# A change to a kernel

A Trainium2 kernel in Tile. Each change is traced through the code before it is run; then its result is given, and at the end why.

## The inputs

From the reference program:

~~~python
D_MODEL = 1024
BATCH = 1
SEQ = 1024
DEPTH = 1
N_MEM = 256
D_MIX = D_MODEL
ML_HEADS = 4
ML_DH = D_MIX // 2 // ML_HEADS
ML_W = ML_HEADS * ML_DH
ML_CHUNK = 64
CONV_W = 4
FX_HEADS = 8
FX_DH = (D_MIX - ML_W) // FX_HEADS
FX_W = FX_HEADS * FX_DH
Q_BLOCK = 128
X_HEADS = 4
X_DH = D_MODEL // X_HEADS
D_FF = 4 * D_MODEL
EPS = 1e-6
IN_SIZES = (2 * ML_W, ML_W, ML_W, ML_HEADS, ML_HEADS, FX_W, FX_W, FX_W, FX_HEADS)
IN_COLS = 4 * ML_W + 2 * ML_HEADS + 3 * FX_W + FX_HEADS
kernel_name = "hymba_mlstm_fox_hybrid"
_drawn_inputs = setup_inputs
def setup_inputs(seed: int = 0) -> dict:
    key = jax.random.key(seed)
    ks = jax.random.split(key, 24)
    f32 = jnp.float32
    def w(k, shape, fan_in):
        return jax.random.normal(k, shape, f32) * (fan_in ** -0.5)
    def gain(k, shape):
        return 1.0 + 0.1 * jax.random.normal(k, shape, f32)
    def small(k, shape):
        return 0.01 * jax.random.normal(k, shape, f32)
    return {
        "x": jax.random.normal(ks[0], (BATCH, SEQ, D_MODEL), f32),
        "mem": jax.random.normal(ks[1], (BATCH, N_MEM, D_MODEL), f32),
        "ln1": gain(ks[2], (DEPTH, D_MODEL)),
        "w_in": w(ks[3], (DEPTH, D_MODEL, IN_COLS), D_MODEL),
        "ml_conv_w": w(ks[4], (DEPTH, CONV_W, 2 * ML_W), CONV_W),
        "ml_conv_b": small(ks[5], (DEPTH, 2 * ML_W)),
        "ml_b_i": small(ks[6], (DEPTH, ML_HEADS)),
        "ml_b_f": 3.0 + 0.1 * jax.random.normal(ks[7], (DEPTH, ML_HEADS), f32),
        "ml_norm": gain(ks[8], (DEPTH, ML_W)),
        "fx_b_f": 3.0 + 0.1 * jax.random.normal(ks[9], (DEPTH, FX_HEADS), f32),
        "w_out": w(ks[10], (DEPTH, D_MIX, D_MODEL), D_MIX),
        "ln_x": gain(ks[11], (DEPTH, D_MODEL)),
        "ln_mem": gain(ks[12], (DEPTH, D_MODEL)),
        "w_xq": w(ks[13], (DEPTH, D_MODEL, D_MODEL), D_MODEL),
        "w_xkv": w(ks[14], (DEPTH, D_MODEL, 2 * D_MODEL), D_MODEL),
        "w_xo": w(ks[15], (DEPTH, D_MODEL, D_MODEL), D_MODEL),
        "ln2": gain(ks[16], (DEPTH, D_MODEL)),
        "w_ff1": w(ks[17], (DEPTH, D_MODEL, D_FF), D_MODEL),
        "w_ff2": w(ks[18], (DEPTH, D_FF, D_MODEL), D_FF),
        "ln_f": gain(ks[19], (D_MODEL,)),
    }
def setup_inputs(seed=0):
    import zlib
    import numpy as np
    out = dict(_drawn_inputs(seed))
    spreads = {}
    factors = {'ml_conv_b': 8.0,
     'ml_b_i': 64.0,
     'ml_b_f': 30.192,
     'fx_b_f': 31.696,
     'ln_x': 5.23,
     'ln_mem': 3.704}
    for name, (base, spread) in spreads.items():
        noise = np.random.default_rng([zlib.crc32(name.encode()), seed]).standard_normal(out[name].shape)
        drawn = base * np.exp(spread * noise) if base else spread * noise
        out[name] = __import__('jax').numpy.asarray(drawn.astype(out[name].dtype))
    for name, factor in factors.items():
        out[name] = (out[name] * factor).astype(out[name].dtype)
    return out
~~~

## The kernel

This version passes the check below. Parts that the changes do not touch are left out, as marked.

~~~python
from contextlib import ExitStack
import numpy as np
import concourse.bass as bass
import concourse.tile as tile
from concourse import mybir
from concourse._compat import with_exitstack
F32 = mybir.dt.float32
F32R = mybir.dt.float32r
AF = mybir.ActivationFunctionType
ALU = mybir.AluOpType
PSUM = bass.MemoryType.PSUM
DRAM = bass.MemoryType.DRAM
P = 128
T = 1024
TH = 512
D = 1024
KT = D // P
NM = 256
MLH = 4
FXH = 8
FXD = 64
XH = 4
# ... lines 23 to 25 left out
def log1p_poly(degree=11):
# ... lines 27 to 29 left out
    c = np.polynomial.chebyshev.Chebyshev.fit(x, np.log1p(x) / x, degree - 1, domain=[0, 1])
    return [float(v) for v in c.convert(kind=np.polynomial.Polynomial).coef[::-1]]
@with_exitstack
def hybrid_layer(ctx: ExitStack, tc: tile.TileContext, a: dict, out: bass.AP):
    nc = tc.nc
    v, s, g = nc.vector, nc.scalar, nc.gpsimd
    pool = ctx.enter_context(tc.tile_pool(name="sb", bufs=1))
    psum = ctx.enter_context(tc.tile_pool(name="ps", bufs=1, space=PSUM))
    dram = ctx.enter_context(tc.tile_pool(name="dr", bufs=1, space=DRAM))
    count = [0]
    def name(tag):
        count[0] += 1
        return f"{tag}_{count[0]}"
    def sb(tag, shape, bufs, dt=F32):
# ... lines 44 to 50 stand in the diff
    def z4():
# ... lines 52 to 74 stand in the diff
    causal = const("causal", [P, P], BF16)
    g.memset(causal, 0.0)
    g.affine_select(out=causal, in_=causal, pattern=[[-1, P]], compare_op=ALU.is_ge, fill=-BIG, base=0, channel_multiplier=1)
    half = const("half", [P, 8])
    g.memset(half, -0.5)
    vec = const("vec", [P, a["vec"].shape[1]])
    def split(hi, lo, src, scale=None):
        if scale is None:
            s.activation(hi, src, AF.Copy)
            v.tensor_tensor(out=lo, in0=src, in1=hi.bitcast(F32), op=ALU.subtract)
        else:
            s.activation(hi, src, AF.Copy, scale=scale)
            v.scalar_tensor_tensor(out=lo, in0=src, scalar=scale, in1=hi.bitcast(F32), op0=ALU.mult, op1=ALU.subtract)
    def weights(src):
        raw = sb("wr", [P, 1024], 2)
        load(raw, src)
        hi = sb("wh", [P, 1024], 3, F32R)
        lo = sb("wl", [P, 1024], 3, F32R)
        split(hi, lo, raw)
        return hi, lo
    def mm3(ps, w, x, first, last):
        nc.tensor.matmul(ps, w[1], x[0], start=first, stop=False)
        nc.tensor.matmul(ps, w[0], x[1], start=False, stop=False)
        nc.tensor.matmul(ps, w[0], x[0], start=False, stop=last)
    def both(pair, f):
        return f(pair[0]), f(pair[1])
    def rsqrt_cols(out_, sums, scale, n):
        var = col("var", n)
        v.tensor_scalar(out=var, in0=sums, scalar1=scale, scalar2=EPS, op0=ALU.mult, op1=ALU.add)
        y = col("y", n)
        g.tensor_tensor(out=y, in0=var, in1=half[:, :n], op=ALU.pow)
        t = col("t", n)
        v.tensor_tensor(out=t, in0=y, in1=y, op=ALU.mult)
        v.tensor_tensor(out=t, in0=t, in1=var, op=ALU.mult)
        v.tensor_scalar(out=t, in0=t, scalar1=-0.5, scalar2=1.5, op0=ALU.mult, op1=ALU.add)
        v.tensor_tensor(out=out_, in0=y, in1=t, op=ALU.mult)
    def spread(ps, cols, n):
        for t in range(n):
# ... lines 113 to 144 stand in the diff
    VEC = {}
    at = 0
    for n_, w_ in (("ln1", 8), ("ln_x", 8), ("ln_mem", 8), ("ln2", 8), ("ln_f", 8), ("conv_w", 32), ("conv_b", 8), ("ml_norm", 4), ("b_i", 1), ("b_f", 1)):
        VEC[n_] = at
        at += w_
# ... lines 150 to 201 stand in the diff
        n_ = src.stop - src.start
        split(wg[:, :, dst : dst + n_], wg[:, :, dst + 32 : dst + 32 + n_], wg_raw[:, :, src])
    lf = w4((GW, T))
    ii = w4((GW, T))
    for hf in range(2):
        ps = mm()
        for k in range(KT):
            for p_ in (1, 0):
# ... lines 210 to 218 stand in the diff
    poly = log1p_poly()
    q = w4((GW, T))
    v.tensor_scalar(out=q, in0=e, scalar1=poly[0], scalar2=poly[1], op0=ALU.mult, op1=ALU.add)
    v.tensor_tensor(out=q, in0=q, in1=e, op=ALU.mult)
    for c in poly[2:]:
        v.scalar_tensor_tensor(out=q, in0=q, scalar=c, in1=e, op0=ALU.add, op1=ALU.mult)
    v.scalar_tensor_tensor(out=lf, in0=lf, scalar=0.0, in1=q, op0=ALU.min, op1=ALU.subtract)
    on = w4((GW, T))
    g.memset(on, 1.0)
    cum = e
    v.tensor_tensor_scan(out=cum, data0=on, data1=lf, initial=0.0, op0=ALU.mult, op1=ALU.add)
# ... lines 230 to 232 left out
    v.tensor_tensor_scan(out=run[0:MLH], data0=rel[0:MLH], data1=rel[0:MLH], initial=0.0, op0=ALU.max, op1=ALU.max)
    top = lf
    v.tensor_tensor(out=top[0:MLH], in0=cum[0:MLH], in1=run[0:MLH], op=ALU.add)
    neg = on
    v.tensor_scalar(out=neg[0:MLH], in0=run[0:MLH], scalar1=-1.0, scalar2=None, op0=ALU.mult)
    rows = dram.tile([MLH, T], F32, name="rows")
    load(rows, neg[0:MLH])
# ... lines 240 to 246 stand in the diff
    decay = dram.tile([2, 2, GW, T], F32, name="decay")
    cut = (w4(dt=F32R)[:GW], w4(dt=F32R)[:GW])
    for sign in range(2):
        split(cut[0], cut[1], cum, 1.0 - 2.0 * sign)
        for p_ in range(2):
            load(decay[sign, p_], cut[p_].bitcast(F32))
    def token_major(w_src, sink):
        for c in range(2):
            ws = [both(weights(w_src[c, i]), lambda t: t.rearrange("p (k c) -> p k c", k=4)) for i in range(2)]
            for t in range(8):
                hf, tt = divmod(t, 4)
                ps = mm()[:, 0:256]
                for k in range(KT):
                    x = both(h[hf], lambda z: z[:, k, tt * P : (tt + 1) * P])
                    mm3(ps, x, both(ws[k // 4], lambda z: z[:, k % 4]), k == 0, k == KT - 1)
                sink(t, c, ps)
    def conv_silu(n, hi, lo):
        w = weights(a["w_in"][n])
# ... lines 265 to 271 stand in the diff
        for j in range(1, 4):
            v.scalar_tensor_tensor(out=y, in0=z[:, j : j + T], scalar=vec[:, cw + j : cw + j + 1], in1=y, op0=ALU.mult, op1=ALU.add)
        t = z[:, 0:T]
        s.activation(t, y, AF.Tanh, scale=0.5)
        v.scalar_tensor_tensor(out=y, in0=t, scalar=1.0, in1=y, op0=ALU.add, op1=ALU.mult)
        split(hi, lo, y, 0.5)
# ... lines 278 to 284 stand in the diff
        dens = col("dens", 8)
        sqs = col("sqs", 8)
        for hf in range(2):
            nmb = w2("a")
            load(nmb, rows[hd : hd + 1, hf * TH : hf * TH + TH].broadcast_to([P, TH]))
            num = ov_()
            acc = w2("b")
            last = 4 * hf + 3
# ... lines 293 to 299 stand in the diff
                s.activation(wt[:, c0:], nmb[:, c0:], AF.Exp, bias=gcol[:, j, hd : hd + 1])
                if j >= 4 * hf:
                    n_ = d0 * P + P - c0
                    g.affine_select(out=wt[:, c0 : c0 + n_], in_=wt[:, c0 : c0 + n_], pattern=[[1, n_]], compare_op=ALU.is_ge, fill=0.0, base=c0 - d0 * P, channel_multiplier=-1)
                v.scalar_tensor_tensor(out=wt[:, c0:], in0=sp[:, c0:], scalar=float(P) ** -0.5, in1=wt[:, c0:], op0=ALU.mult, op1=ALU.mult)
                wh, wl = w2("d", dt=F32R), w2("e", dt=F32R)
                split(wh[:, c0:], wl[:, c0:], wt[:, c0:])
                if j:
                    g.tensor_tensor(out=acc[:, c0:], in0=wt[:, c0:], in1=acc[:, c0:], op=ALU.add)
# ... lines 309 to 315 stand in the diff
            sum_cols(ps[:, 4:8], sq, 4)
            s.activation(dens[:, 4 * hf : 4 * hf + 4], ps[:, 0:4], AF.Abs)
            v.tensor_copy(sqs[:, 4 * hf : 4 * hf + 4], ps[:, 4:8])
            nums.append(nsb)
        v.tensor_tensor(out=dens, in0=dens, in1=emc[:, :, hd], op=ALU.max)
        rd = col("rd", 8)
        v.reciprocal(rd, dens)
        v.tensor_tensor(out=sqs, in0=sqs, in1=rd, op=ALU.mult)
        v.tensor_tensor(out=sqs, in0=sqs, in1=rd, op=ALU.mult)
# ... lines 325 to 331 stand in the diff
            v.scalar_tensor_tensor(out=y, in0=og[:, hf * TH : hf * TH + TH], scalar=1.0, in1=y, op0=ALU.add, op1=ALU.mult)
            yh, yl = w2("y", dt=F32R), y.bitcast(F32R)
            split(yh, yl, y, 0.5)
            load(mix[hf, 0, :, hd], yh.bitcast(F32))
            load(mix[hf, 1, :, hd], yl.bitcast(F32))
    fqk = dram.tile([2, 2, 4, P, T], F32, name="fqk")
# ... lines 338 to 351 stand in the diff
        k = (w4(dt=F32R), w4(dt=F32R))
        conv_silu(hd, *q)
# ... lines 354 to 362 stand in the diff
        if hd < MLH - 1:
            ready = ml_project(hd + 1)
        else:
            token_major(a["w_fv"], fv_sink)
        fx_project(0, hd)
        fx_project(1, hd)
    fv = []
    for t in range(8):
        o = w4(dt=F32R)
        load(o.bitcast(F32), fvd[t].rearrange("p a b -> p (a b)"))
        fv.append(o.rearrange("p (h c) -> p h c", h=FXH))
    stacks = []
    for _ in range(2):
        t = act().rearrange("p a b -> p (a b)").rearrange("p (i c) -> p i c", i=4)
        g.memset(t[0:FXD, 2:4].bitcast(F32), 0.0)
        g.memset(t[32:34, 2].bitcast(F32), 1.0)
        g.memset(t[0:2, 3].bitcast(F32), 1.0)
        stacks.append(t)
    def fx_load(hd):
        n, e = divmod(hd, 2)
        hs = stacks[hd % 2]
        rng = slice(e * FXD, e * FXD + FXD)
        lo_, up = slice(0, FXD), slice(FXD, P)
        for rows_, i, which, part in ((lo_, 0, 0, 0), (up, 0, 0, 1), (lo_, 1, 1, 0), (up, 1, 1, 0), (up, 2, 0, 0), (up, 3, 1, 1)):
# ... lines 387 to 495 stand in the diff
        load(kx.bitcast(F32), kxd[hd].rearrange("p e k c -> p (e k c)"))
        load(vx.bitcast(F32), vxd[hd].rearrange("p e m c -> p (e m c)"))
# ... lines 498 to 533 stand in the diff
            for m in range(2):
                mm3(ov, both(vx_parts, lambda z: z[:, m, kk * P : (kk + 1) * P]), pts[m], m == 0, m == 1)
            split(oh[:, n], ol[:, n], ov)
    os_ = []
    for hf in range(2):
        oh, ol = act(), act()
# ... lines 540 to 546 stand in the diff
            for _, _, ps in proj(weights(a["w_xo"][n]), os_, 1, order=[(hf, 0)]):
# ... lines 548 to 559 stand in the diff
        ws = {}
        order = [(n, hf) for n in range(4) for hf in range(2)]
        if b == 0:
            order = [(n, hf) for hf in range(2) for n in range(3)] + order[6:]
        for n, hf in order:
            if n not in ws:
# ... lines 566 to 578 stand in the diff
                at = n // 2
                w = both(weights(a["w_ff2"][b, at]), lambda t: t.rearrange("p (k c) -> p k c", k=4))
            ps = mm()
# ... lines 582 to 591 stand in the diff
            v.scalar_tensor_tensor(out=y, in0=x2[hf][:, k], scalar=vec[:, VEC["ln_f"] + k : VEC["ln_f"] + k + 1], in1=rb, op0=ALU.mult, op1=ALU.mult)
            load(out[:, k, hf * TH : hf * TH + TH], y)
def _layout(i):
    f = lambda n: np.asarray(i[n])
    fm = lambda x: np.ascontiguousarray(x.T.reshape(8, 128, -1).transpose(1, 0, 2))
    vc = lambda x: x.reshape(-1, 128).T
    w_in = f("w_in")[0]
# ... lines 599 to 606 stand in the diff
        + [f("ml_conv_w")[0].reshape(4, 8, 128).transpose(2, 1, 0).reshape(128, 32)]
        + [vc(f("ml_conv_b")[0]), vc(f("ml_norm")[0]), pad(f("ml_b_i")[0]), pad(np.concatenate([f("ml_b_f")[0], f("fx_b_f")[0]]))],
        axis=1,
    )
    xkv = f("w_xkv")[0]
    return {
        "x": fm(f("x")[0]),
        "mem": fm(f("mem")[0]),
# ... lines 615 to 626 stand in the diff
    }
def kernel(**inputs):
    import concourse.bacc as _bacc
    from concourse.bass_utils import run_bass_kernel_spmd as _run
    arrays = _layout(inputs)
    nc = _bacc.Bacc("TRN2", target_bir_lowering=False, num_devices=1)
    aps = {n: nc.dram_tensor(n, x.shape, mybir.dt.from_np(x.dtype), kind="ExternalInput").ap() for n, x in arrays.items()}
    out = nc.dram_tensor("out", [P, KT, T], F32, kind="ExternalOutput").ap()
# ... lines 635 to 638 left out
    return np.ascontiguousarray(y.transpose(2, 1, 0)).reshape(1, T, D)
~~~

## The check

Each version is built for the chip and then run in the instruction-level simulator with its race detector on. The run must end, and the outputs must be finite and agree with the reference within bounds. A version can fail by a data race, a semaphore race, a deadlock, NaN or inf, wrong values, a read of memory that it has not written, or a refusal by the build. The simulator fills memory that was never written with NaN and refuses most reads of bytes that still belong to an earlier tile. Tile gives a tile its slot at its first write; tiles of one tag take their slots in the order in which the code first writes them, while other ready work may be reordered; a deadlock over slots is found when the kernel is built.

## Change 1, to the kernel above

~~~diff
--- before.py
+++ after.py
@@ -44,7 +44,7 @@
         return pool.tile(shape, dt, tag=tag, name=name(tag), bufs=bufs)
     def act(dt=F32R):
         return sb("act", [P, 8, TH], 6, dt)
-    BUFS = dict(a=2, b=2, c=2, d=2, e=2, f=2, g=1, p=2, y=1)
+    BUFS = dict(a=1, b=2, c=2, d=2, e=2, f=2, p=2, y=1)
     def w4(shape=(P, 1024), dt=F32):
         t = sb("w4", [P, 1024], 9, dt)[: shape[0]]
         return t.rearrange("p (a b) -> p a b", b=shape[2]) if len(shape) == 3 else t
@@ -52,23 +52,30 @@
         return sb("z4", [P, T + 3], 2)
     def w2(tag, n=512, dt=F32, p=P):
         return sb("r_" + tag, [P, 512], BUFS[tag], dt)[:p, :n]
-    def col(tag, n=1, bufs=4):
+    def col(tag, n=1, bufs=3):
         return sb("c_" + tag, [P, 8], bufs)[:, :n]
+    def ps_tile(tag, bufs, width=512):
+        return psum.tile([P, width], F32, tag=tag, name=name(tag), bufs=bufs)
     def sc():
-        return psum.tile([P, 512], F32, tag="sc", name=name("sc"), bufs=3)
+        return ps_tile("sc", 2, 1024)
     def tp():
-        return psum.tile([P, 512], F32, tag="tp", name=name("tp"), bufs=2)
+        return ps_tile("tp", 2)
+    def ov_():
+        return ps_tile("ov", 1)
+    turn = [0]
+    banks = ["mm", "tp", "tp"]
     def mm():
-        return psum.tile([P, 512], F32, tag="mm", name=name("mm"), bufs=2)
-    def ov_():
-        return psum.tile([P, 512], F32, tag="ov", name=name("ov"), bufs=1)
+        turn[0] += 1
+        tag = banks[turn[0] % len(banks)]
+        return ps_tile(tag, 1 if tag == "mm" else 2)
     def const(n, shape, dt=F32):
         return pool.tile(shape, dt, tag=n, name=n, bufs=1)
     load = nc.sync.dma_start
-    ones = const("ones", [P, P])
+    ones = const("ones", [P, 1])
     g.memset(ones, 1.0)
     ident = const("ident", [P, P])
-    g.affine_select(out=ident, in_=ones, pattern=[[-1, P]], compare_op=ALU.is_equal, fill=0.0, base=0, channel_multiplier=1)
+    g.memset(ident, 1.0)
+    g.affine_select(out=ident, in_=ident, pattern=[[-1, P]], compare_op=ALU.is_equal, fill=0.0, base=0, channel_multiplier=1)
     BF16 = mybir.dt.bfloat16
     identb = const("identb", [P, P], BF16)
     v.tensor_copy(identb, ident)
@@ -113,32 +120,39 @@
             nc.tensor.matmul(ps[:, t * P : (t + 1) * P], cols[:, t : t + 1].broadcast_to([P, P]), ident, start=True, stop=True)
     def sum_cols(ps, src, n):
         for t in range(n):
-            nc.tensor.matmul(ps[:, t : t + 1], src[:, t * P : (t + 1) * P], ones[:, 0:1], start=True, stop=True)
-    def norm_spread(x, n=TH):
-        acc = w2("b", n)
+            nc.tensor.matmul(ps[:, t : t + 1], src[:, t * P : (t + 1) * P], ones, start=True, stop=True)
+    def square_sum(acc, x, first):
+        sq = acc if first else w2("c")
+        s.activation(sq, x, AF.Square)
+        if not first:
+            v.tensor_tensor(out=acc, in0=sq, in1=acc, op=ALU.add)
+    def rsqrt_row(acc, r, nt, parts=1):
+        ps = ov_()
+        for t in range(nt):
+            for e in range(parts):
+                at = (e * nt + t) * P
+                nc.tensor.matmul(ps[:, t : t + 1], acc[:, at : at + P], ones, start=e == 0, stop=e == parts - 1)
+        rsqrt_cols(r, ps[:, :nt], 1.0 / D, nt)
+        rb = ov_()
+        spread(rb, r, nt)
+        return rb[:, : nt * P]
+    def norm_spread(x):
+        acc = w2("b")
         for k in range(KT):
-            sq = acc if k == 0 else w2("c", n)
-            s.activation(sq, x[:, k], AF.Square)
-            if k:
-                v.tensor_tensor(out=acc, in0=sq, in1=acc, op=ALU.add)
-        nt = n // P
-        ps = tp()
-        sum_cols(ps, acc, nt)
-        r = col("r", nt)
-        rsqrt_cols(r, ps[:, :nt], 1.0 / D, nt)
-        rb = tp()
-        spread(rb, r, nt)
-        return rb
-    def norm_split(x, gain, hi, lo, n=TH):
-        rb = norm_spread(x, n)
+            square_sum(acc, x[:, k], k == 0)
+        return rsqrt_row(acc, col("r", 4), 4)
+    def norm_split(x, gain, hi, lo):
+        rb = norm_spread(x)
         for k in range(KT):
-            h = w2("f", n)
-            v.scalar_tensor_tensor(out=h, in0=x[:, k], scalar=vec[:, gain + k : gain + k + 1], in1=rb[:, :n], op0=ALU.mult, op1=ALU.mult)
+            h = w2("f")
+            v.scalar_tensor_tensor(out=h, in0=x[:, k], scalar=vec[:, gain + k : gain + k + 1], in1=rb, op0=ALU.mult, op1=ALU.mult)
             split(hi[:, k], lo[:, k], h)
-    def proj(w, x, tiles, kn=KT, order=None):
+    row = const("row", [P, T])
+    rcol = const("rcol", [P, 8])
+    def proj(w, x, tiles, kn=KT, order=None, into=None):
         wv = both(w, lambda t: t.rearrange("p (k c) -> p k c", k=kn))
         for half, n in order or [(hf, n) for n in range(tiles) for hf in range(2)]:
-            ps = mm()
+            ps = mm() if into is None else into
             for k in range(kn):
                 mm3(ps, both(wv, lambda t: t[:, k, n * P : (n + 1) * P]), both(x[half], lambda t: t[:, k]), k == 0, k == kn - 1)
             yield n, half, ps
@@ -150,52 +164,58 @@
     load(vec, a["vec"])
     kxd = dram.tile([XH, P, 2, 2, NM], F32, name="kxd")
     vxd = dram.tile([XH, P, 2, 2, NM], F32, name="vxd")
-    def mem_norm():
-        xm = act(F32).rearrange("p a b -> p (a b)")[:, : KT * NM].rearrange("p (k c) -> p k c", k=KT)
-        load(xm, a["mem"])
-        hm = act().rearrange("p a b -> p (a b)").rearrange("p (e k c) -> p e k c", e=2, k=KT)
-        norm_split(xm, VEC["ln_mem"], hm[:, 0], hm[:, 1], NM)
-        return hm
+    hmd = dram.tile([P, 2, KT, NM], F32, name="hmd")
+    row_m = const("row_m", [P, NM])
+    rcol_m = const("rcol_m", [P, 2])
+    def mem_prepare():
+        acc = w2("b")
+        for i in range(KT // 2):
+            raw = w2("f")
+            load(raw.rearrange("p (k c) -> p k c", k=2), a["mem"][:, 2 * i : 2 * i + 2])
+            square_sum(acc, raw, i == 0)
+            hi = w2("p", dt=F32R)
+            for e in range(2):
+                c = slice(e * NM, e * NM + NM)
+                gain = vec[:, VEC["ln_mem"] + 2 * i + e :][:, 0:1]
+                split(hi[:, c], raw[:, c].bitcast(F32R), raw[:, c], gain)
+            for p_, t in enumerate((hi.bitcast(F32), raw)):
+                load(hmd[:, p_, 2 * i : 2 * i + 2], t.rearrange("p (k c) -> p k c", k=2))
+        s.activation(row_m, rsqrt_row(acc, rcol_m, 2, 2), AF.Copy)
     def mem_keys(hm, n):
         w = both(weights(a["w_xk"][n]), lambda t: t.rearrange("p (k c) -> p k c", k=KT))
         ps = mm()
         for k in range(KT):
             mm3(ps[:, :NM], both(w, lambda t: t[:, k]), (hm[:, 0, k], hm[:, 1, k]), k == 0, k == KT - 1)
-        hi, lo = w2("p", NM, F32R), w2("p", NM, F32R)
-        split(hi, lo, ps[:, :NM])
+        lo = w2("p", NM)
+        v.tensor_tensor(out=lo, in0=ps[:, :NM], in1=row_m, op=ALU.mult)
+        hi = w2("p", NM, F32R)
+        split(hi, lo.bitcast(F32R), lo)
         load(kxd[n // 2, :, 0, n % 2], hi.bitcast(F32))
-        load(kxd[n // 2, :, 1, n % 2], lo.bitcast(F32))
-    def mem_values(hm, c):
-        pss = [mm(), mm()]
-        for i in range(4):
-            w = both(weights(a["w_xv"][c, i]), lambda t: t.rearrange("p (k c) -> p k c", k=2))
-            for t in range(2):
-                for k in range(2 * i, 2 * i + 2):
-                    x = (hm[:, 0, k, t * P : (t + 1) * P], hm[:, 1, k, t * P : (t + 1) * P])
-                    mm3(pss[t], x, both(w, lambda z: z[:, k % 2]), k == 0, k == KT - 1)
+        load(kxd[n // 2, :, 1, n % 2], lo)
+    def mem_values(hm, hd):
+        ws = [both(weights(a["w_xv"][hd, i]), lambda t: t.rearrange("p (k c) -> p k c", k=4)) for i in range(2)]
         for t in range(2):
-            ps = pss[t]
-            hi, lo = w2("p", dt=F32R), w2("p", dt=F32R)
-            split(hi, lo, ps)
-            for e in range(2):
-                load(vxd[2 * c + e, :, 0, t], hi[:, e * NM : (e + 1) * NM].bitcast(F32))
-                load(vxd[2 * c + e, :, 1, t], lo[:, e * NM : (e + 1) * NM].bitcast(F32))
-    hm = mem_norm()
+            ps = mm()[:, :NM]
+            for k in range(KT):
+                x = (hm[:, 0, k, t * P : (t + 1) * P], hm[:, 1, k, t * P : (t + 1) * P])
+                mm3(ps, x, both(ws[k // 4], lambda z: z[:, k % 4]), k == 0, k == KT - 1)
+            o = w2("p", dt=F32R).rearrange("p (e c) -> p e c", e=2)
+            split(o[:, 0], o[:, 1], ps, rcol_m[:, t : t + 1])
+            load(vxd[hd, :, :, t], o.bitcast(F32))
+    wg_raw = z4()[:, : KT * 16].rearrange("p (k c) -> p k c", k=KT)
+    load(wg_raw, a["w_gate"])
     xs = [act(F32), act(F32)]
     h = [(act(), act()), (act(), act())]
-    for k in range(KT):
-        load(xs[0][:, k], a["x"][:, k, 0:TH])
-    for k in range(0, KT, 4):
-        load(xs[1][:, k : k + 4], a["x"][:, k : k + 4, TH:])
     for hf in range(2):
-        norm_split(xs[hf], VEC["ln1"], *h[hf])
-    for n in range(8):
-        mem_keys(hm, n)
-    for n in range(2):
-        mem_values(hm, n)
+        for k in range(KT):
+            load(xs[hf][:, k], a["x"][:, k, hf * TH : hf * TH + TH])
+    for hf in range(2):
+        acc = w2("b")
+        for k in range(KT):
+            split(h[hf][0][:, k], h[hf][1][:, k], xs[hf][:, k], vec[:, VEC["ln1"] + k :][:, 0:1])
+            square_sum(acc, xs[hf][:, k], k == 0)
+        s.activation(row[:, hf * TH : hf * TH + TH], rsqrt_row(acc, rcol[:, 4 * hf : 4 * hf + 4], 4), AF.Copy)
     GW = 12
-    wg_raw = z4()[:, : KT * 16].rearrange("p (k c) -> p k c", k=KT)
-    load(wg_raw, a["w_gate"])
     wg = w4((P, KT, P), F32R)
     g.memset(wg.bitcast(F32), 0.0)
     for src, dst in ((slice(0, 4), 0), (slice(4, 16), 64)):
@@ -210,9 +230,11 @@
                 nc.tensor.matmul(ps, wg[:, k], h[hf][p_][:, k], start=k == 0 and p_ == 1, stop=k == KT - 1 and p_ == 0)
         sl = slice(hf * TH, hf * TH + TH)
         for dst, q, b in ((ii, 0, "b_i"), (lf, 64, "b_f")):
-            t = w2("g", TH, p=GW)
+            t = w2("c", p=GW)
             s.activation(t, ps[q + 32 : q + 32 + GW], AF.Copy)
-            v.scalar_tensor_tensor(out=dst[:, sl], in0=ps[q : q + GW], scalar=vec[0:GW, VEC[b] : VEC[b] + 1], in1=t, op0=ALU.add, op1=ALU.add)
+            v.tensor_tensor(out=t, in0=ps[q : q + GW], in1=t, op=ALU.add)
+            v.tensor_tensor(out=t, in0=t, in1=row[:GW, sl], op=ALU.mult)
+            v.tensor_scalar(out=dst[:, sl], in0=t, scalar1=vec[0:GW, VEC[b] : VEC[b] + 1], scalar2=None, op0=ALU.add)
     e = w4((GW, T))
     s.activation(e, lf, AF.Abs)
     s.activation(e, e, AF.Exp, scale=-1.0)
@@ -240,7 +262,7 @@
     gcol = const("gcol", [P, 8, MLH])
     emc = const("emc", [P, 8, MLH])
     for dst, src in ((gcol, rel), (emc, top)):
-        tps = tp()
+        tps = ov_()
         for j in range(8):
             nc.tensor.transpose(tps[:, j * MLH : (j + 1) * MLH], src[0:MLH, j * P : (j + 1) * P], ident[:MLH, :MLH])
         s.activation(dst.rearrange("p a b -> p (a b)"), tps[:, : 8 * MLH], AF.Copy if dst is gcol else AF.Exp, scale=1.0 if dst is gcol else -1.0)
@@ -265,7 +287,7 @@
         z = z4()
         g.memset(z[:, 0:3], 0.0)
         for _, hf, ps in proj(w, h, 1):
-            s.activation(z[:, 3 + hf * TH : 3 + hf * TH + TH], ps, AF.Copy)
+            v.tensor_tensor(out=z[:, 3 + hf * TH : 3 + hf * TH + TH], in0=ps, in1=row[:, hf * TH : hf * TH + TH], op=ALU.mult)
         y = z4()[:, :T]
         cw = VEC["conv_w"] + 4 * n
         v.tensor_scalar(out=y, in0=z[:, 0:T], scalar1=vec[:, cw : cw + 1], scalar2=vec[:, VEC["conv_b"] + n : VEC["conv_b"] + n + 1], op0=ALU.mult, op1=ALU.add)
@@ -278,7 +300,7 @@
     mix = dram.tile([2, 2, P, KT, TH], F32, name="mix")
     mv = (act(), act())
     def mv_sink(t, c, ps):
-        split(mv[0][:, t, c * 256 : c * 256 + 256], mv[1][:, t, c * 256 : c * 256 + 256], ps)
+        split(mv[0][:, t, c * 256 : c * 256 + 256], mv[1][:, t, c * 256 : c * 256 + 256], ps, rcol[:, t : t + 1])
     def ml_head(hd, q, k, og):
         fac = col("fac", 8)
         nums = []
@@ -293,7 +315,9 @@
             for j in range(last + 1):
                 d0 = max(0, j - 4 * hf)
                 c0 = min(d0 * P, 256)
-                sp = sc()
+                if j % 2 == 0:
+                    spp = sc()
+                sp = spp[:, j % 2 * 512 : j % 2 * 512 + 512]
                 ks = both(k, lambda z: z[:, j * P : (j + 1) * P])
                 mm3(sp[:, c0:], ks, both(q, lambda z: z[:, hf * TH + c0 : hf * TH + TH]), True, True)
                 wt = acc if j == 0 else w2("c")
@@ -309,7 +333,7 @@
                 mm3(num[:, c0:], both(mv, lambda z: z[:, j, hd * P : (hd + 1) * P]), (wh[:, c0:], wl[:, c0:]), j == 0, j == last)
             nsb = w2("f")
             s.activation(nsb, num, AF.Copy)
-            sq = w2("g")
+            sq = w2("c")
             s.activation(sq, num, AF.Square)
             ps = sc()
             sum_cols(ps[:, 0:4], acc, 4)
@@ -325,7 +349,7 @@
         rsqrt_cols(fac, sqs, 1.0 / P, 8)
         v.tensor_tensor(out=fac, in0=fac, in1=rd, op=ALU.mult)
         for hf in range(2):
-            fb = sc()
+            fb = sc()[:, :TH]
             spread(fb, fac[:, 4 * hf : 4 * hf + 4], 4)
             y = nums[hf]
             v.scalar_tensor_tensor(out=y, in0=y, scalar=vec[:, VEC["ml_norm"] + hd : VEC["ml_norm"] + hd + 1], in1=fb, op0=ALU.mult, op1=ALU.mult)
@@ -338,14 +362,16 @@
     def fx_project(which, n):
         w = weights(a["w_in"][12 + 4 * which + n])
         for _, hf, ps in proj(w, h, 1):
-            hi, lo = w2("p", dt=F32R), w2("p", dt=F32R)
-            split(hi, lo, ps, FXD ** -0.5 if which == 0 else None)
+            lo = w2("p")
+            v.scalar_tensor_tensor(out=lo, in0=ps, scalar=1.0 if which else FXD ** -0.5, in1=row[:, hf * TH : hf * TH + TH], op0=ALU.mult, op1=ALU.mult)
+            hi = w2("p", dt=F32R)
+            split(hi, lo.bitcast(F32R), lo)
             load(fqk[which, 0, n, :, hf * TH : hf * TH + TH], hi.bitcast(F32))
-            load(fqk[which, 1, n, :, hf * TH : hf * TH + TH], lo.bitcast(F32))
+            load(fqk[which, 1, n, :, hf * TH : hf * TH + TH], lo)
     fvd = dram.tile([8, P, 2, 512], F32, name="fvd")
     def fv_sink(t, c, ps):
         o = w2("p", dt=F32R).rearrange("p (h c) -> p h c", h=4)
-        split(o[:, :, 0:FXD], o[:, :, FXD:], ps.rearrange("p (h c) -> p h c", h=4))
+        split(o[:, :, 0:FXD], o[:, :, FXD:], ps.rearrange("p (h c) -> p h c", h=4), rcol[:, t : t + 1])
         load(fvd[t, :, c], o.rearrange("p h c -> p (h c)").bitcast(F32))
     def ml_project(hd):
         q = (w4(dt=F32R), w4(dt=F32R))
@@ -354,9 +380,12 @@
         conv_silu(MLH + hd, *k)
         og = w4()
         for _, hf, ps in proj(weights(a["w_in"][8 + hd]), h, 1):
-            s.activation(og[:, hf * TH : hf * TH + TH], ps, AF.Tanh, scale=0.5)
+            o = og[:, hf * TH : hf * TH + TH]
+            v.tensor_tensor(out=o, in0=ps, in1=row[:, hf * TH : hf * TH + TH], op=ALU.mult)
+            s.activation(o, o, AF.Tanh, scale=0.5)
         return q, k, og
     token_major(a["w_mv"], mv_sink)
+    mem_prepare()
     ready = ml_project(0)
     for hd in range(MLH):
         ml_head(hd, *ready)
@@ -387,109 +416,108 @@
             load(hs[rows_, i].bitcast(F32), fqk[which, part, n, rng, :])
         for at_, i, sign in ((0, 2, 0), (32, 3, 1)):
             load(hs[at_ : at_ + 2, i].bitcast(F32), decay[sign, :, MLH + hd, :])
-    def fx_head(hd, om):
-        e = hd % 2
-        rng = slice(e * FXD, e * FXD + FXD)
-        qs, kh, qs2, kl = (stacks[e][:, i] for i in range(4))
-        for hf in range(2):
-            pt = act(F32).rearrange("p a b -> p (a b)").rearrange("p (i c) -> p i c", i=4)
-            for d in range(4):
-                i = 4 * hf + d
-                wid = (i + 1) * P
-                npc = 1 if wid <= 512 else 2
-                pw = wid // npc
-                it = slice(i * P, (i + 1) * P)
-                mx, den, rden = col("mx", 2), col("den", 2), col("rden")
-                sps = []
-                for b in range(npc):
-                    sp = sc()
-                    pc = max(pw, 256)
-                    cols = slice(b * pw, b * pw + pc)
-                    nc.tensor.matmul(sp[:, :pc], qs2[:, it], kl[:, cols], start=True, stop=False)
-                    nc.tensor.matmul(sp[:, :pc], qs[:, it], kh[:, cols], start=False, stop=b < npc - 1)
-                    if b == npc - 1:
-                        nc.tensor.matmul(sp[:, pw - P : pw], identb, causal, start=False, stop=True)
-                    v.tensor_reduce(out=mx[:, b : b + 1], in_=sp[:, :pw], axis=mybir.AxisListType.X, op=ALU.max, negate=True)
-                    sps.append(sp)
-                if npc == 2:
-                    v.tensor_tensor(out=mx[:, 0:1], in0=mx[:, 0:1], in1=mx[:, 1:2], op=ALU.min)
-                for b in range(npc):
-                    s.activation(pt[:, d, b * pw : (b + 1) * pw], sps[b][:, :pw], AF.Exp, bias=mx[:, 0:1], accum_out=den[:, b : b + 1])
-                if npc == 2:
-                    v.tensor_tensor(out=den[:, 0:1], in0=den[:, 0:1], in1=den[:, 1:2], op=ALU.add)
-                v.reciprocal(rden, den[:, 0:1])
-                g.tensor_scalar(out=pt[:, d, :wid], in0=pt[:, d, :wid], scalar1=rden, scalar2=1.0, op0=ALU.mult, op1=ALU.mult)
-            last = 4 * hf + 3
-            ov = ov_()
-            for j in range(last + 1):
-                d0 = max(0, j - 4 * hf)
-                c0 = min(d0 * P, 256)
-                ps = tp()
-                for d in range(d0, 4):
-                    nc.tensor.transpose(ps[:, d * P : (d + 1) * P], pt[:, d, j * P : (j + 1) * P], ident)
-                ph, pl = w2("d", dt=F32R), w2("e", dt=F32R)
-                if d0 == 3:
-                    g.memset(ph[:, 256:384].bitcast(F32), 0.0)
-                    g.memset(pl[:, 256:384].bitcast(F32), 0.0)
-                split(ph[:, d0 * P :], pl[:, d0 * P :], ps[:, d0 * P :])
-                vt = fv[j][:, hd]
-                nc.tensor.matmul(ov[:, c0:], vt, pl[:, c0:], start=j == 0, stop=False)
-                nc.tensor.matmul(ov[:, c0:], vt, ph[:, c0:], start=False, stop=j == last)
-            t = w2("g")
-            s.activation(t[0:FXD], ov[FXD:], AF.Copy)
-            v.tensor_tensor(out=om[hf][rng], in0=ov[0:FXD], in1=t[0:FXD], op=ALU.add)
+    def fx_scores(hd, hf):
+        qs, kh, qs2, kl = (stacks[hd % 2][:, i] for i in range(4))
+        pt = act(F32).rearrange("p a b -> p (a b)").rearrange("p (i c) -> p i c", i=4)
+        for d in range(4):
+            i = 4 * hf + d
+            wid = (i + 1) * P
+            it = slice(i * P, (i + 1) * P)
+            mx, den, rden = col("mx"), col("den"), col("rden")
+            sp = sc()
+            for c0 in range(0, wid, 512):
+                c1 = min(c0 + 512, wid)
+                c2 = max(c1, c0 + 256)
+                nc.tensor.matmul(sp[:, c0:c2], qs2[:, it], kl[:, c0:c2], start=True, stop=False)
+                nc.tensor.matmul(sp[:, c0:c2], qs[:, it], kh[:, c0:c2], start=False, stop=c1 < wid)
+            nc.tensor.matmul(sp[:, wid - P : wid], identb, causal, start=False, stop=True)
+            v.tensor_reduce(out=mx, in_=sp[:, :wid], axis=mybir.AxisListType.X, op=ALU.max, negate=True)
+            s.activation(pt[:, d, :wid], sp[:, :wid], AF.Exp, bias=mx, accum_out=den)
+            v.reciprocal(rden, den)
+            g.tensor_scalar(out=pt[:, d, :wid], in0=pt[:, d, :wid], scalar1=rden, scalar2=1.0, op0=ALU.mult, op1=ALU.mult)
+        return pt
+    def fx_values(hd, hf, pt, om):
+        rng = slice(hd % 2 * FXD, hd % 2 * FXD + FXD)
+        last = 4 * hf + 3
+        ov = ov_()
+        for j in range(last + 1):
+            d0 = max(0, j - 4 * hf)
+            c0 = min(d0 * P, 256)
+            ps = tp()
+            for d in range(d0, 4):
+                nc.tensor.transpose(ps[:, d * P : (d + 1) * P], pt[:, d, j * P : (j + 1) * P], ident)
+            ph, pl = w2("d", dt=F32R), w2("e", dt=F32R)
+            if d0 == 3:
+                g.memset(ph[:, 256:384].bitcast(F32), 0.0)
+                g.memset(pl[:, 256:384].bitcast(F32), 0.0)
+            split(ph[:, d0 * P :], pl[:, d0 * P :], ps[:, d0 * P :])
+            vt = fv[j][:, hd]
+            nc.tensor.matmul(ov[:, c0:], vt, pl[:, c0:], start=j == 0, stop=False)
+            nc.tensor.matmul(ov[:, c0:], vt, ph[:, c0:], start=False, stop=j == last)
+        t = w2("c")
+        s.activation(t[0:FXD], ov[FXD:], AF.Copy)
+        v.tensor_tensor(out=om[hf][rng], in0=ov[0:FXD], in1=t[0:FXD], op=ALU.add)
     x1d = dram.tile([2, P, KT, TH], F32, name="x1d")
-    def mix_load(k0):
-        out_ = []
-        for hf in range(2):
-            t = act().rearrange("p (e k) c -> p e k c", e=2)
-            for p_ in range(2):
-                load(t[:, p_].bitcast(F32), mix[hf, p_, :, k0 : k0 + 4])
-            out_.append((t[:, 0], t[:, 1]))
-        return out_
+    def mix_load(k0, hf):
+        t = act().rearrange("p (e k) c -> p e k c", e=2)
+        for p_ in range(2):
+            load(t[:, p_].bitcast(F32), mix[hf, p_, :, k0 : k0 + 4])
+        return t[:, 0], t[:, 1]
     def out_proj(part, src, hf, sink):
         for c in range(4):
             w = both(weights(a["w_out"][part, c]), lambda t: t.rearrange("p (k c) -> p k c", k=4))
             for e in range(2):
-                for hf_ in hf:
-                    ps = mm()
-                    for k in range(4):
-                        mm3(ps, both(w, lambda t: t[:, k, e * P : (e + 1) * P]), both(src[hf_], lambda t: t[:, k]), k == 0, k == 3)
-                    sink(2 * c + e, hf_, ps)
+                ps = mm()
+                for k in range(4):
+                    mm3(ps, both(w, lambda t: t[:, k, e * P : (e + 1) * P]), both(src, lambda t: t[:, k]), k == 0, k == 3)
+                sink(2 * c + e, hf, ps)
     def half_sink(n, hf, ps):
         t = w2("p")
         load(t, a["x"][:, n, hf * TH : hf * TH + TH])
         v.tensor_tensor(out=t, in0=ps, in1=t, op=ALU.add)
         load(x1d[hf, :, n], t)
+    hm = act().rearrange("p a b -> p (a b)").rearrange("p (e k c) -> p e k c", e=2, k=KT)
+    load(hm.bitcast(F32), hmd)
+    mix_ml = mix_load(0, 0)
+    banks[:] = ["mm"]
     fx_load(0)
-    for hd in range(FXH):
-        if hd + 1 < FXH:
-            fx_load(hd + 1)
-        if hd % 2 == 0:
+    fx_load(1)
+    groups = [(hd, hf) for hd in range(FXH) for hf in range(2)]
+    pts = {groups[0]: fx_scores(*groups[0])}
+    for at, (hd, hf) in enumerate(groups):
+        if at + 1 < len(groups):
+            pts[groups[at + 1]] = fx_scores(*groups[at + 1])
+        if hf and hd + 2 < FXH:
+            fx_load(hd + 2)
+        if hd % 2 == 0 and hf == 0:
             om = [w2("f"), w2("f")]
-        fx_head(hd, om)
+        fx_values(hd, hf, pts.pop((hd, hf)), om)
         if hd % 2:
-            for hf in range(2):
-                hi, lo = w2("p", dt=F32R), om[hf].bitcast(F32R)
-                split(hi, lo, om[hf])
-                load(mix[hf, 0, :, MLH + hd // 2], hi.bitcast(F32))
-                load(mix[hf, 1, :, MLH + hd // 2], lo.bitcast(F32))
-    out_proj(0, mix_load(0), (0, 1), half_sink)
-    mix_fx = mix_load(MLH)
-    x1 = []
+            hi, lo = w2("y", dt=F32R), om[hf].bitcast(F32R)
+            split(hi, lo, om[hf])
+            load(mix[hf, 0, :, MLH + hd // 2], hi.bitcast(F32))
+            load(mix[hf, 1, :, MLH + hd // 2], lo.bitcast(F32))
+    for n in range(8):
+        mem_keys(hm, n)
+    for n in range(XH):
+        mem_values(hm, n)
+    out_proj(0, mix_ml, 0, half_sink)
+    out_proj(0, mix_load(0, 1), 1, half_sink)
+    banks[:] = ["mm", "tp", "tp"]
+    mix_fx = [mix_load(MLH, hf) for hf in range(2)]
+    h2 = []
     for hf in range(2):
-        y = act(F32)
+        hi, lo = act(), act()
+        acc = w2("b")
         def full_sink(n, hf, ps):
             t = w2("p")
             load(t, x1d[hf, :, n])
-            v.tensor_tensor(out=y[:, n], in0=ps, in1=t, op=ALU.add)
-            load(x1d[hf, :, n], y[:, n])
-        out_proj(1, mix_fx, (hf,), full_sink)
-        x1.append(y)
-    h2 = []
-    for hf in range(2):
-        hi, lo = act(), act()
-        norm_split(x1[hf], VEC["ln_x"], hi, lo)
+            v.tensor_tensor(out=t, in0=ps, in1=t, op=ALU.add)
+            load(x1d[hf, :, n], t)
+            split(hi[:, n], lo[:, n], t, vec[:, VEC["ln_x"] + n :][:, 0:1])
+            square_sum(acc, t, n == 0)
+        out_proj(1, mix_fx[hf], hf, full_sink)
+        s.activation(row[:, hf * TH : hf * TH + TH], rsqrt_row(acc, col("r", 4), 4), AF.Copy)
         h2.append((hi, lo))
     def cross_head(hd, hf, oh, ol):
         kx, vx = w4(dt=F32R), w4(dt=F32R)
@@ -498,36 +526,32 @@
         kx, vx = (t.rearrange("p (e k c) -> p e k c", e=2, k=2) for t in (kx, vx))
         vx_parts = (vx[:, 0], vx[:, 1])
         q = []
+        qp = sc()
         for kk in range(2):
             t = w4(dt=F32R).rearrange("p (e c) -> p e c", e=2)
-            for _, _, ps in proj(weights(a["w_xq"][2 * hd + kk]), h2, 1, order=[(hf, 0)]):
-                split(t[:, 0], t[:, 1], ps, 1.0 / 16.0)
+            for _, _, ps in proj(weights(a["w_xq"][2 * hd + kk]), h2, 1, order=[(hf, 0)], into=qp[:, kk * TH : kk * TH + TH]):
+                qf = w2("f")
+                v.scalar_tensor_tensor(out=qf, in0=ps, scalar=1.0 / 16.0, in1=row[:, hf * TH : hf * TH + TH], op0=ALU.mult, op1=ALU.mult)
+                split(t[:, 0], t[:, 1], qf)
             q.append((t[:, 0], t[:, 1]))
         pts = [(w2("d", dt=F32R), w2("e", dt=F32R)) for _ in range(2)]
-        for ip in range(2):
-            pr = w2("a")
-            den, rden, mxc = col("den", 2), col("rden", 2), col("mx", 2)
-            sp = sc()
-            for ii_ in range(2):
-                tok = slice((2 * ip + ii_) * P, (2 * ip + ii_ + 1) * P)
-                for kk in range(2):
-                    n = 2 * hd + kk
-                    mm3(sp[:, ii_ * NM : (ii_ + 1) * NM], both(q[kk], lambda z: z[:, tok]), (kx[:, 0, kk], kx[:, 1, kk]), kk == 0, kk == 1)
-            v.tensor_reduce(out=mxc, in_=sp.rearrange("p (h c) -> p h c", h=2), axis=mybir.AxisListType.X, op=ALU.max, negate=True)
-            for ii_ in range(2):
-                c = slice(ii_ * NM, (ii_ + 1) * NM)
-                s.activation(pr[:, c], sp[:, c], AF.Exp, bias=mxc[:, ii_ : ii_ + 1], accum_out=den[:, ii_ : ii_ + 1])
-            v.reciprocal(rden, den)
-            for ii_ in range(2):
-                c = slice(ii_ * NM, (ii_ + 1) * NM)
-                g.tensor_scalar(out=pr[:, c], in0=pr[:, c], scalar1=rden[:, ii_ : ii_ + 1], scalar2=1.0, op0=ALU.mult, op1=ALU.mult)
+        pr = z4()[:, :T].rearrange("p (i c) -> p i c", i=4)
+        den, rden, mxc = col("den", 4), col("rden", 4), col("mx", 4)
+        sp = sc().rearrange("p (i c) -> p i c", i=4)
+        for i in range(4):
+            for kk in range(2):
+                mm3(sp[:, i], both(q[kk], lambda z: z[:, i * P : (i + 1) * P]), (kx[:, 0, kk], kx[:, 1, kk]), kk == 0, kk == 1)
+        v.tensor_reduce(out=mxc, in_=sp, axis=mybir.AxisListType.X, op=ALU.max, negate=True)
+        for i in range(4):
+            s.activation(pr[:, i], sp[:, i], AF.Exp, bias=mxc[:, i : i + 1], accum_out=den[:, i : i + 1])
+        v.reciprocal(rden, den)
+        for i in range(4):
+            g.tensor_scalar(out=pr[:, i], in0=pr[:, i], scalar1=rden[:, i : i + 1], scalar2=1.0, op0=ALU.mult, op1=ALU.mult)
+        for m in range(2):
             ps = tp()
-            for m in range(2):
-                for ii_ in range(2):
-                    nc.tensor.transpose(ps[:, (2 * m + ii_) * P : (2 * m + ii_ + 1) * P], pr[:, ii_ * NM + m * P : ii_ * NM + (m + 1) * P], ident)
-            for m in range(2):
-                th, tl = pts[m]
-                split(th[:, ip * 256 : ip * 256 + 256], tl[:, ip * 256 : ip * 256 + 256], ps[:, m * 256 : m * 256 + 256])
+            for i in range(4):
+                nc.tensor.transpose(ps[:, i * P : (i + 1) * P], pr[:, i, m * P : (m + 1) * P], ident)
+            split(*pts[m], ps)
         for kk in range(2):
             n = 2 * hd + kk
             ov = ov_()
@@ -540,7 +564,8 @@
         for hd in range(XH):
             cross_head(hd, hf, oh, ol)
         os_.append((oh, ol))
-    x2 = []
+    x2, h3 = [], []
+    banks[:] = ["mm", "tp", "tp"]
     for hf in range(2):
         y = act(F32)
         for n in range(KT):
@@ -548,12 +573,10 @@
                 t = w2("p")
                 load(t, x1d[hf, :, n])
                 v.tensor_tensor(out=y[:, n], in0=ps, in1=t, op=ALU.add)
+        hi, lo = act(), act()
+        norm_split(y, VEC["ln2"], hi, lo)
+        h3.append((hi, lo))
         x2.append(y)
-    h3 = []
-    for hf in range(2):
-        hi, lo = act(), act()
-        norm_split(x2[hf], VEC["ln2"], hi, lo)
-        h3.append((hi, lo))
     NB = 8
     def ff_up(b):
         us = [(w4(dt=F32R), w4(dt=F32R)) for _ in range(4)]
@@ -566,13 +589,13 @@
                 ws[n] = weights(a["w_ff1"][4 * b + n])
             for _, _, ps in proj(ws[n], h3, 1, order=[(hf, 0)]):
                 sl = slice(hf * TH, hf * TH + TH)
-                r = w2("a")
+                r = w2("b")
                 s.activation(r, ps, AF.Relu)
                 v.tensor_tensor(out=r, in0=r, in1=r, op=ALU.mult)
                 split(us[n][0][:, sl], us[n][1][:, sl], r)
         return us
-    def ff_down(b, us):
-        order = [(n, hf) for n in range(KT) for hf in range(2)] if b < NB - 1 else [(n, hf) for hf in range(2) for n in range(KT)]
+    def ff_down(b, us, halves):
+        order = [(n, hf) for n in range(KT) for hf in halves]
         at = None
         for n, hf in order:
             if at != n // 2:
@@ -582,10 +605,11 @@
             for k in range(4):
                 mm3(ps, both(w, lambda t: t[:, k, (n % 2) * P : (n % 2 + 1) * P]), both(us[k], lambda t: t[:, hf * TH : hf * TH + TH]), k == 0, k == 3)
             v.tensor_tensor(out=x2[hf][:, n], in0=ps, in1=x2[hf][:, n], op=ALU.add)
-    for b in range(NB):
-        us = ff_up(b)
-        ff_down(b, us)
+    for b in range(NB - 1):
+        ff_down(b, ff_up(b), (0, 1))
+    us = ff_up(NB - 1)
     for hf in range(2):
+        ff_down(NB - 1, us, (hf,))
         rb = norm_spread(x2[hf])
         for k in range(KT):
             y = w2("f")
@@ -599,8 +623,7 @@
     o = np.cumsum([0, 1024, 512, 512, 4, 4, 512, 512, 512, 8])
     part = lambda n: w_in[:, o[n] : o[n + 1]]
     stat = lambda w, c=128: np.ascontiguousarray(w.reshape(w.shape[0] // 128, 128, w.shape[1] // c, c).transpose(2, 1, 0, 3)).reshape(w.shape[1] // c, 128, -1)
-    mov = lambda w: np.ascontiguousarray(w.reshape(4, 2, 128, 512).transpose(0, 2, 1, 3)).reshape(4, 128, 1024)
-    mov4 = lambda w: np.ascontiguousarray(w.reshape(2, 4, 128, 2, 256).transpose(3, 0, 2, 1, 4)).reshape(2, 2, 128, 1024)
+    mov = lambda w: np.ascontiguousarray(w.reshape(2, 4, 128, -1, 256).transpose(3, 0, 2, 1, 4)).reshape(-1, 2, 128, 1024)
     pad = lambda x: np.pad(x, (0, 128 - x.size))[:, None]
     vec = np.concatenate(
         [vc(f(n).reshape(-1)) for n in ("ln1", "ln_x", "ln_mem", "ln2", "ln_f")]
@@ -615,12 +638,12 @@
         "vec": np.ascontiguousarray(vec),
         "w_gate": np.ascontiguousarray(np.concatenate([part(3), part(4), part(8)], axis=1).reshape(8, 128, 16).transpose(1, 0, 2)),
         "w_in": np.concatenate([stat(part(n)) for n in (0, 2, 5, 6)]),
-        "w_mv": mov4(part(1)),
-        "w_fv": mov4(part(7)),
+        "w_mv": mov(part(1)),
+        "w_fv": mov(part(7)),
         "w_out": np.stack([stat(f("w_out")[0][512 * e : 512 * e + 512], 256) for e in range(2)]),
         "w_xq": stat(f("w_xq")[0]),
         "w_xk": stat(np.ascontiguousarray(xkv[:, :1024])),
-        "w_xv": np.stack([mov(np.ascontiguousarray(xkv[:, 1024 + 512 * c : 1536 + 512 * c])) for c in range(2)]),
+        "w_xv": mov(xkv[:, 1024:]),
         "w_xo": stat(f("w_xo")[0]),
         "w_ff1": stat(f("w_ff1")[0]),
         "w_ff2": np.stack([stat(f("w_ff2")[0][512 * b : 512 * b + 512], 256) for b in range(8)]),
~~~

### Trace

1. Hunks in order.
- BUFS: `a` 2→1, `g` dropped; `col` bufs 4→3.
- PSUM: `sc` 2×1024, `tp` 2, `ov` 1, `mm` 1; `mm()` rotates over `banks`.
- `ones` [P,1]; `ident` built in place.
- New `square_sum`, `rsqrt_row` (two `ov_()`), `row`, `rcol`, `into`.
- `mem_prepare`, `hmd`, `row_m`, `rcol_m`; keys and values scaled late; `wg_raw` loaded earlier; `h` split with gain only.
- Gates, `conv_silu`, sinks, `fx_project`, `og` scaled by `row`/`rcol`.
- `ml_head`: one `sc` tile per j pair.
- Fox split into scores/values, one group ahead; `hm`, `mix_ml` loaded before it; memory and out projections after it.
- `full_sink` does the norm; `cross_head` on 1024-wide `sc`; ln2 inside the hf loop; ff order; `mov`.

2. PSUM: sc 2×4096 + tp 2×2048 + ov 2048 + mm 2048 = 16384 bytes, all 8 banks. Bufs per tag agree: tp 2, mm 1.

3. SBUF per partition. Added: row 4096, row_m 1024, rcol 32, rcol_m up to 32 = 5184. Removed: `a` 2048, `g` 2048, `ones` 512−32 = 480, one 32-byte slot for each of var, y, t, r, dens, sqs, rd, fac, mx, den, rden = 352; sum 4928. Net about +256 bytes. Large tags: act 98304, w4 36864, wr 8192, wh+wl 24576, z4 2×4128 = 8256, w2 14×2048 = 28672; 204864. With row and row_m 209984; ident 512, identb 256, causal 256, half 32, vec 352, gcol+emc 256, rcol pair 64, ones 32, cols 11×96 = 1056: 212800. About 208 KiB is about 212,800, leaving almost nothing. The exact padding and limit belong to the builder, so this stays a narrow fit.

4. Does single-slot `ov` cycle in `rsqrt_row`? `ps` is read by `rsqrt_cols`, which writes `r`; `spread(rb, r, nt)` needs only `r` and the slot `ps` then frees. With parts=2: t=0 uses at=0, 256; t=1 uses 128, 384. Each group ends before the next `start`, which clears bits, not data. `acc` columns are (e, token), so all 8 k are summed. In `norm_split`, `rb` stays live while `f` tiles are taken and `hi` and `lo` are first written.

5. `act` slots (6), start. xs0, xs1, then h0 pair, h1 pair: six. `mv` takes the xs slots after the last split and square. After the ml loop `h` and `mv` die; stacks 2, `hm`, `mix_ml` take four.

6. Fox loop: two slots remain for `pt`. at=0: pt(0,0), pt(0,1) live. at=1: pt(1,0) needs pt(0,0) released by values(0,0), written earlier. at=15: no new scores. `hm` and `mix_ml` are released after the loop in code, but no `pt` needs their slots. `mix_load(0,1)` gets a freed slot.

7. Stack overwrite: at (hd,1), `fx_load(hd+2)` rewrites stack hd%2. Scores (hd,0) and (hd,1) were traced by at−1; scores traced at this trip are (hd+1,0), on the other stack. Scores (hd+2,0) come two trips later. Both hazards lie on one tile, tracked by Tile.

8. Fox score columns. i=0: wid 128, c1=128, c2=256; the extra columns are written but the reduce reads `:wid`. i=4: wid 640; c0=0 writes 0:512 with stop; c0=512, c1=640, c2=768, second bank; causal at 512:640 accumulates where bits are set. i=7: 512:1024, causal 896:1024. i=3: causal 384:512 in bank 0. No matmul crosses a bank; kl columns stay under 1024. Values read `pt[:, d, j]` for d≥d0, so j ≤ 4hf+d is within wid.

9. `om` (two `f` slots): om[0] first written at (even,0), om[1] at (even,1); released by the `mix` loads at (odd,0), (odd,1), before the next pair. `mx`, `den`, `rden` die within one d, so three bufs suffice.

10. `p` tag (2 slots). `mem_keys` and `fx_project`: `lo` is written first, then `hi`; `split` reads `lo`, writes `hi`, then `lo` in place. The next `lo` waits only on a DMA out. `mem_prepare`: `raw` is read as a plain AP and overwritten through `bitcast(F32R)` after Square and the Copy read it; the passing `yl` is the same construction, and here the order Square, Copy, in-place subtract is traced on one tile. `hmd` gets both parts for k 0..7 before `load(hm..., hmd)`.

11. `wh`/`wl` have 3 bufs; `mem_values` holds 2. With banks `["mm"]`, each `ps` is freed by its `tensor_tensor`, split or sink before the next group. Index: `w_xv[hd, i]` from `mov` on [1024,1024] gives -1 = 4, shape [4,2,128,1024]; k = 4i + k%4. `w_mv` gives 2. `vxd[hd, :, :, t]` is [P,2,NM], matching `o`; reader `vx[:, e][:, m, kk*P]` matches.

12. `mm()` rotation against other `tp` use: every `mm()` tile is consumed by its sink before two more are written. In `ml_head`, `spp` is live over j, j+1 while `wt` and `wh` advance; `ps = sc()` and `fb` follow in order. `sq = w2("c")` follows the last `wt`. `nmb` with a=1: hf=1 waits on the last Exp of hf=0, earlier in code. `mem_prepare`'s `acc` (b) dies before `ml_head`.

13. Scales. Feature-major outputs use `row` (tokens on the free axis); token-major use `rcol[:, t]`, t = 4hf+tt, written by `rsqrt_row(acc, rcol[:, 4*hf:...])`. Gates: (hi+lo)·row + bias. `t`, `row[:GW]`, `vec[0:GW]` all start at partition 0; `ps[64:76]` is the one PSUM input. `scale` as a [P,1] pointer on ScalarE is allowed by the Trainium skill, ScalarE: Activation LUTs. ScalarE's rounded product and VectorE's product minus `hi` stay consistent, since `lo` subtracts the stored `hi`. `row` is rewritten for ln_x after all ln1 readers are traced.

14. `act` after fox: mix_fx 2, h2 4 = six; earlier tiles are dead by then. cross hf=0 needs oh, ol: mix_fx slots, both freed by out_proj(1). hf=1 takes h2[0]'s. Then y0 and h3[0].hi take h2[1]'s two slots; h3[0].lo needs os_[0], freed once proj hf=0 ends, which precedes the norm. y1 takes the other os_[0] slot; h3[1] takes os_[1]'s after proj hf=1. Six live at the end.

15. `cross_head`: `qp` halves are separate banks; `sp` is the second `sc` slot. sp[:,0], sp[:,1] share bank 0, but group i=0 finishes before i=1 starts. `pts` hold 2 d and 2 e, first written m=0 then m=1, each [m-tokens, 512]. w4: kx, vx, two q; the `fv` tiles are dead. `x1d` is read, then written, through `t` in `full_sink`; tracked tile.

16. `wg_raw` holds one z4 slot until the `wg` split, ahead of `conv_silu`. The final `ff_down` per half reloads w_ff2 since `at = None`. The `spread` loop and stack load lists are printed and unchanged.

17. Weighing: no certain fault was found. The open risk is SBUF, almost at the limit by step 3, then slot tightness in `act`. The riskiest new access is `fx_load(hd + 2)` overwriting a stack, closed by `if hf and hd + 2 < FXH` standing after both scores of that head. The forecast is a pass.

Verdict before the run: it passes the check (chance of passing: 62 in 100).

### Result

The version passed the check.

## Why change 1 passed

A near version deadlocked:

~~~text
DeadlockException: Deadlock detected!
Tile wh_1241_6110 (needed by I-6112, InstActivation from kernel.py::90) is waiting for a slot of tag 'wh' of pool 'sb' (bufs=3); all of that tag's slots are held by wh_1232_6056, wh_1235_6074, wh_1238_6092.
Tile mm_1230_6053 (needed by I-6066, InstMatmult from kernel.py::103) is waiting for a slot of tag 'mm' of pool 'ps' (bufs=1); all of that tag's slots are held by mm_1229_6052.
Tile wr_1252_6162 (needed by I-6163, InstDMACopy from kernel.py::97) is waiting for a slot of tag 'wr' of pool 'sb' (bufs=2); all of that tag's slots are held by wr_1240_6108, wr_1249_6144.
[cut]
~~~

From that version to this one (the hunks that bear on the fault; 3 others are left out):

~~~diff
--- before.py
+++ after.py
@@ -193,19 +193,14 @@
         load(kxd[n // 2, :, 0, n % 2], hi.bitcast(F32))
         load(kxd[n // 2, :, 1, n % 2], lo)
-    def mem_values(hm, c):
-        pss = [mm(), mm()]
-        for i in range(4):
-            w = both(weights(a["w_xv"][c, i]), lambda t: t.rearrange("p (k c) -> p k c", k=2))
-            for t in range(2):
-                for k in range(2 * i, 2 * i + 2):
-                    x = (hm[:, 0, k, t * P : (t + 1) * P], hm[:, 1, k, t * P : (t + 1) * P])
-                    mm3(pss[t], x, both(w, lambda z: z[:, k % 2]), k == 0, k == KT - 1)
+    def mem_values(hm, hd):
+        ws = [both(weights(a["w_xv"][hd, i]), lambda t: t.rearrange("p (k c) -> p k c", k=4)) for i in range(2)]
         for t in range(2):
-            ps = pss[t]
-            hi, lo = w2("p", dt=F32R), w2("p", dt=F32R)
-            split(hi, lo, ps, rcol_m[:, t : t + 1])
-            for e in range(2):
-                load(vxd[2 * c + e, :, 0, t], hi[:, e * NM : (e + 1) * NM].bitcast(F32))
-                load(vxd[2 * c + e, :, 1, t], lo[:, e * NM : (e + 1) * NM].bitcast(F32))
+            ps = mm()[:, :NM]
+            for k in range(KT):
+                x = (hm[:, 0, k, t * P : (t + 1) * P], hm[:, 1, k, t * P : (t + 1) * P])
+                mm3(ps, x, both(ws[k // 4], lambda z: z[:, k % 4]), k == 0, k == KT - 1)
+            o = w2("p", dt=F32R).rearrange("p (e c) -> p e c", e=2)
+            split(o[:, 0], o[:, 1], ps, rcol_m[:, t : t + 1])
+            load(vxd[hd, :, :, t], o.bitcast(F32))
     wg_raw = z4()[:, : KT * 16].rearrange("p (k c) -> p k c", k=KT)
     load(wg_raw, a["w_gate"])
~~~

The tight place is `mem_values`. It runs after `banks[:] = ["mm"]`, so every `mm()` returns a tile of tag `mm`, and `ps_tile(tag, 1 if tag == "mm" else 2)` gives that tag one slot. The deciding rule is Tile's: a tile takes its slot at its first write, in code order within a tag, and keeps it until its last access.

The passing code takes `ps = mm()[:, :NM]` inside `for t in range(2)`, runs all 8 k, and splits it before the next `mm()`. Its `ws` holds 2 of the 3 `wh` slots.

The near version had `pss = [mm(), mm()]`, both accumulating across `for i in range(4)`. The message names no variables; the counter in `name` identifies them, since two consecutive `mm` names are followed by three names (`wr`, `wh`, `wl`) per `weights` call: `mm_1230` is `pss[1]`, waiting on `mm_1229`, `pss[0]`. `pss[0]` needs the i=3 weights, `wh_1241`. The three `wh` slots, `wh_1232`, `wh_1235` and `wh_1238` (i=0, 1, 2), stay held until `pss[1]` reads them, which closes the cycle. The build found it, so no program resulted.

The same `pss` lines stood in the kernel before the change, protected by `mm` having `bufs=2`. The simulator pass settles nothing about the chip (not run).

The trace in hindsight. The forecast was right. Step 11 decided it: one `ps` live under `["mm"]`, 2 of 3 `wh` slots held. Step 17 named `fx_load(hd + 2)` as the riskiest access; the near version broke on the `mm` slot in `mem_values`.

One false phrase, in step 13: "`ps[64:76]` is the one PSUM input". That holds for `lf`; for `ii`, with q = 0, the input is `ps[0:12]`.

Step 3's total of 212800 bytes recounts, but it rested on guessed padding, a guessed limit and left-out lines that may allocate. The result settles that SBUF fits and that six `act` slots suffice (steps 6 and 14).

To carry over. When a change lowers a PSUM tag's `bufs` or narrows the tags a helper such as `mm()` hands out, count at every call site how many of its tiles accumulate at once. Check also whether the weight tiles they read can be released while one accumulator waits for a slot.
